# A change to a kernel

A Trainium2 kernel in raw Bass. Each change is traced through the code before it is run; then its result is given, and at the end why.

## The inputs

From the reference program:

~~~python
D_MODEL = 1024
BATCH = 1
SEQ = 512
DEPTH = 1
D_POOL = D_MODEL // 2
POOL_WINDOWS = (2, 4, 8, 16)
N_POOL_GROUPS = len(POOL_WINDOWS)
POOL_GROUP_DIM = D_POOL // N_POOL_GROUPS
V_HEAD_DIM = 64
N_HEADS = (D_MODEL // 2) // V_HEAD_DIM
D_ATTN = N_HEADS * V_HEAD_DIM
D_MIX = D_POOL + D_ATTN
QK_NOPE_DIM = 64
QK_ROPE_DIM = 32
QK_DIM = QK_NOPE_DIM + QK_ROPE_DIM
Q_LORA_RANK = D_MODEL // 4
KV_LORA_RANK = D_MODEL // 8
ROPE_THETA = 10000.0
Q_BLOCK = 128
D_IN_PROJ = D_POOL + Q_LORA_RANK + KV_LORA_RANK + QK_ROPE_DIM
N_EXPERTS = 32
TOP_K = 4
D_EXPERT = D_MODEL
SWIGLU_ALPHA = 1.702
SWIGLU_LIMIT = 7.0
MOE_BLOCK = 128
RMS_EPS = 1e-6
H_A = 4
DK_A = 128
DV_A = 128
W_A = H_A * DV_A
CONV_W = 4
CHUNK = 64
H_B = 4
R_KV = 128
DV_B = 128
W_B = H_B * DV_B
H_IDX = 8
D_IDX = 64
TOPK_MAX = 256
N_BUCKETS = 32
MAX_EXACT = 16
MAX_DIST = 128
EPS = 1e-6
SPLITS = (3 * W_A, W_A, H_A, H_A, H_B * R_KV, R_KV, W_B, H_IDX * D_IDX, D_IDX, H_IDX)
D_IN = 3792
def setup_inputs(seed=0):
    out = dict(first_inputs(seed))
    for name, value in second_inputs(seed + 1).items():
        if name != "x":
            out[name + "_2"] = value
    return out
def setup_inputs(seed=0):
    import zlib
    import numpy as np
    out = dict(_drawn_inputs(seed))
    spreads = {}
    factors = {'b_gate_up': 8.0,
     'b_down': 8.0,
     'b_ada_2': 4.433,
     'g_gdn_2': 14.35,
     'g_kv_2': 8.0,
     'rel_bias_2': 2.917,
     'g_post_2': 3.882}
    for name, (base, spread) in spreads.items():
        noise = np.random.default_rng([zlib.crc32(name.encode()), seed]).standard_normal(out[name].shape)
        drawn = base * np.exp(spread * noise) if base else spread * noise
        out[name] = __import__('jax').numpy.asarray(drawn.astype(out[name].dtype))
    for name, factor in factors.items():
        out[name] = (out[name] * factor).astype(out[name].dtype)
    return out
~~~

## The kernel

This version passes the check below. Parts that the changes do not touch are left out, as marked.

~~~python
import math
from contextlib import ExitStack
import numpy as np
import concourse.bass as bass
from concourse import mybir
P = 128
F32, BF16, F16 = mybir.dt.float32, mybir.dt.bfloat16, mybir.dt.float16
F32R = mybir.dt.float32r
I32, U32 = mybir.dt.int32, mybir.dt.uint32
ALU = mybir.AluOpType
ACT = mybir.ActivationFunctionType
AX = mybir.AxisListType.X
S, D = 512, 1024
T, KT = S // P, D // P
# ... lines 15 to 21 left out
E, TOPK, DE = 32, 4, 1024
ALPHA, LIMIT = 1.702, 7.0
MAX_EXTRA = 16
CHUNKS = 12
SUM_BANKS = (2, 3, 1, 0, 4, 5, 6, 7)
# ... lines 27 to 32 stand in the diff
D_IN2 = 3792
CONV = 4
KEEP = 128
BUCKETS = 32
GROUPS2 = (3208, 0, 512, 1024, 1536, 2696, 2056)
# ... lines 38 to 53 left out
def constants():
    c = np.zeros((P, NCON), np.float32)
    p = np.arange(P)
    part, free = p[:, None], p[None, :]
    def put(name, value, n):
        c[:, CON[name]:CON[name] + n] = value
    put("ident", part == free, P)
    put("ones", 1.0, P)
    put("upper", part <= free, P)
    put("strict", part < free, P)
    put("negmask", np.where(free <= part, 0.0, NEG), P)
    put("iota", free, P)
    put("token", part + P * np.arange(T)[None, :], T)
# ... lines 67 to 75 left out
    levels[:, 7 * P:8 * P] = part + free == P - 1
    levels[:, 8 * P:] = np.where(part <= free, 0.0, NEG)
    for n in range(7):
        b = 1 << n
        same = part // (2 * b) == free // (2 * b)
        put_at = same & (part % (2 * b) < b) & (free % (2 * b) >= b)
# ... lines 82 to 108 left out
RING = CHUNKS * 2048
REST = 28632
LINE = 128
PARTS_AT = (REST - 2 * (PARTS - EARLY) * 2048) // LINE * LINE
PARTS_END = PARTS_AT + 2 * (PARTS - EARLY) * 2048
def build(nc, a, out):
    with ExitStack() as ctx:
        sems, stages = {}, []
        def sig(name):
            if name not in sems:
                sems[name] = nc.alloc_semaphore(f"{name}_{len(stages)}")
            return sems[name]
        def retire(kept=""):
            done = [n for n in sems if not (kept and n.startswith(kept))]
            nc.clear_and_free_semaphores([sems.pop(n) for n in done])
            nc.all_engine_barrier()
            stages.append(len(done))
        ring = ctx.enter_context(nc.sbuf_tensor("ring", [P, RING], F32))
        rest = ctx.enter_context(nc.sbuf_tensor("rest", [P, REST], F32))
        base = {"ring": nc.sbuf_base - 4 * (RING + REST), "rest": nc.sbuf_base - 4 * REST}
        def rounded(name, where, at, n):
            return nc.alloc_sbuf_tensor_at(name, [P, n], F32R, offset=base[where] + 4 * at)[:]
        assert RAW + 2 * EARLY == CHUNKS
        places = [("ring", at) for at in range(RAW * 2048, RING, 2048)]
        places += [("rest", at) for at in range(PARTS_AT, PARTS_END, 2048)]
        parts = [rounded(f"part{n}", where, at, 2048) for n, (where, at) in enumerate(places)]
        hi = parts[0:EARLY] + parts[2 * EARLY:EARLY + PARTS]
        lo = parts[EARLY:2 * EARLY] + parts[EARLY + PARTS:]
        bank = [ctx.enter_context(nc.psum_tensor(f"bank{n}", [P, 512], F32)) for n in range(8)]
        keep = Place(rest, 0, REST)
        m = {"hi": hi, "lo": lo, "ring": ring, "rest": rest, "rounded": rounded, "bank": bank, "sig": sig}
        m["results"] = [ring[:, at + n * D:at + (n + 1) * D] for at in (RAW * 2048, (RAW + EARLY) * 2048) for n in range(4)]
        m["hT"] = ring[:, 12288:16384].rearrange("p (k n) -> p k n", k=KT)
        m["xg"] = ring[:, 20480:24576].rearrange("p (t d) -> p t d", t=T)
        m["x"] = keep.take(T, D)
# ... lines 144 to 147 left out
        m["gate_row"] = keep.take(D)
# ... lines 149 to 152 left out
        m["slot"] = keep.take(T, E + 2)
        m["gates"] = keep.take(T, TOPK)
        m["dest"] = keep.take(T, TOPK, dt=I32)
        m["extra"] = keep.take(4 * MAX_EXTRA)
        m["extra_i"] = keep.take(2 * MAX_EXTRA + 2, dt=I32)
        m["first_free"] = keep.at
# ... lines 159 to 171 stand in the diff
def con(m, name, n, parts=P):
    return m["con"][0:parts, CON[name]:CON[name] + n]
def col(m, name, n=0, parts=P):
    at = VEC[name] + n
# ... lines 176 to 187 left out
def first_block(nc, a, m):
    sig, bank, ring, rest, x = m["sig"], m["bank"], m["ring"], m["rest"], m["x"]
    keep = Place(rest, m["first_free"], REST)
# ... lines 191 to 194 left out
    xn = head.take(T, D)
# ... lines 196 to 204 left out
    late = Place(rest, keep.at, REST)
    acc, w_ada = late.take(3 * D), late.take(2, 3 * D)
# ... lines 207 to 216 left out
    gate_sum = rest[:, keep.at - 2 * S:keep.at].rearrange("p (a b) -> p a b", a=2)
# ... lines 218 to 224 left out
    h2 = rest[:, keep.at - 2 * GROUPS * S:keep.at].rearrange("p (t d) -> p t d", t=T)
    h2T = mixT
    hT_hi = [m["rounded"](f"A_hT_hi{n}", "ring", 2048 * n, 2048).rearrange("p (k n) -> p k n", k=4) for n in range(2)]
    hT_lo = [m["rounded"](f"A_hT_lo{n}", "rest", at, 2048).rearrange("p (k n) -> p k n", k=4) for n, at in enumerate((parts_at, at_y))]
    u_lo = m["rounded"]("A_w_lo", "ring", 8 * 2048, KT * D_IN1).rearrange("p (k n) -> p k n", k=KT)[:, :, 0:D_POOL]
    u_hi = m["rounded"]("A_w_hi", "ring", 6 * 2048, KT * D_POOL).rearrange("p (k n) -> p k n", k=KT)
    g_ffn = keep.take(D)
    w_router, b_router = keep.take(KT, E), keep.take(E)
    pa, pb = keep.take(S), keep.take(S)
    b_ada_row = rest[:, keep.at - 2 * S:keep.at]
# ... lines 235 to 254 left out
    room = Place(rest, m["room"][0], m["room"][1])
# ... lines 256 to 258 left out
    hot, hot2 = (room.take(T * TOPK, E) for _ in range(2))
# ... lines 260 to 274 left out
    with nc.Block() as block:
        @block.sync
        def _(sp):
            sp.dma_start(m["con"], a["constants"]).then_inc(sig("con_loaded"), 16)
            for t in range(T):
                sp.dma_start(x[:, t, :], a["x"][0, t * P:(t + 1) * P, :]).then_inc(sig(f"x_loaded{t}"), 16)
            rows = [("g_attn", a["g_attn_norm"].rearrange("l (r q) -> (l r) q", q=P)),
# ... lines 282 to 289 left out
                    ("b_ada", a["b_ada_2"][:, 0:2 * D].rearrange("l (r q) -> (l r) q", q=P)),
# ... lines 291 to 293 left out
            for name, src in rows:
                sp.dma_start(vec[VEC[name]:VEC[name] + src.shape[0], :], src).then_inc(sig("vec_loaded"), 16)
# ... lines 296 to 300 left out
            for k in range(2):
                src = a["w_q_b"][0, k * P:(k + 1) * P, :].rearrange("p (h c) -> p h c", h=H1)
                sp.dma_start(w_q[:, k, :].rearrange("p (h c) -> p h c", h=H1), src[:, :, 0:NOPE]).then_inc(sig("w_q_loaded"), 16)
                sp.dma_start(w_qr[:, k, :].rearrange("p (h c) -> p h c", h=H1), src[:, :, NOPE:QK]).then_inc(sig("w_q_loaded"), 16)
            src = a["w_kv_b"][0].rearrange("p (h c) -> p h c", h=H1)
            sp.dma_start(w_k.rearrange("p (h c) -> p h c", h=H1), src[:, :, 0:NOPE]).then_inc(sig("w_kv_loaded"), 16)
            sp.dma_start(w_v.rearrange("p (h c) -> p h c", h=H1), src[:, :, NOPE:P]).then_inc(sig("w_kv_loaded"), 16)
# ... lines 308 to 319 left out
            sp.dma_start(b_ada_row, a["b_ada_2"][:, 2 * D:3 * D].partition_broadcast(P)).then_inc(sig("b_ada2_loaded"), 16)
# ... lines 321 to 323 left out
            for k in range(2, KT):
                sp.wait_ge(sig("ada_added"), k - 1)
                sp.dma_start(w_ada[:, k % 2, :], a["w_ada_2"][0, k * P:(k + 1) * P, :]).then_inc(sig(f"w_ada_loaded{k % 2}"), 16)
                if k >= 3 and k - 3 < RAW:
                    load_chunk(sp, a, m, 0, k - 3, k - 3)
# ... lines 329 to 334 stand in the diff
            sp.wait_ge(sig("h2_stored"), 16 * T)
        @block.gpsimd
        def _(pool):
            chain = Chain(pool, link_p)
# ... lines 339 to 343 left out
            for k in range(2):
                src = w_qr[:, k, :].rearrange("p (h c) -> p h c", h=H1)
                dst = w_swap[:, k, :].rearrange("p (h c) -> p h c", h=H1)
                nc.gpsimd.tensor_copy(dst[:, :, 0:16], src[:, :, 16:32])
                ins = nc.gpsimd.tensor_copy(dst[:, :, 16:32], src[:, :, 0:16])
            ins.then_inc(sig("w_swap_ready"), 1)
            for g in range(GROUPS):
# ... lines 351 to 363 left out
                nc.gpsimd.tensor_tensor(pa, pa, uT[:, g, :], ALU.subtract).then_inc(sig("pool_diff"), 1)
# ... lines 365 to 370 left out
            for t in range(T):
# ... lines 372 to 374 left out
                chain.link(nc.gpsimd.tensor_scalar(xv[:, c1], xv[:, c1], 1.0 / D, EPS, ALU.mult, ALU.add))
# ... lines 376 to 382 left out
            gather_rows(pool, m, f).then_inc(sig("rows_loaded"), 16)
        @block.scalar
        def _(act):
            chain = Chain(act, link_a)
            for t in range(T):
                act.wait_ge(sig(f"x_loaded{t}"), 16)
# ... lines 389 to 482 left out
            def first_hi(c):
                act.wait_ge(sig(f"chunk_loaded{c}"), 16)
                nc.scalar.activation(m["hi"][c], ring[:, c * 2048:(c + 1) * 2048], ACT.Copy).then_inc(sig("first_hi"), 1)
# ... lines 486 to 517 left out
        def _(pe):
# ... lines 519 to 549 left out
            def project_u(g):
# ... lines 551 to 558 left out
                for k in range(KT):
                    for w, h in ((u_hi, hT_hi), (u_lo, hT_hi), (u_hi, hT_lo)):
                        ins = nc.tensor.matmul(bank[2 + g % 2][:], w[:, k, o], h[k // 4][:, k % 4, :], start=(k == 0 and h is hT_hi and w is u_hi), stop=(k == KT - 1 and h is hT_lo))
# ... lines 562 to 719 left out
            for c in range(2):
                nc.tensor.matmul(bank[(3, 1)[c]][:], ones, acc[:, 2 * D + c * 512:2 * D + (c + 1) * 512], start=True, stop=True).then_inc(sig("gate_summed"), 1)
# ... lines 722 to 740 left out
        def _(dve):
# ... lines 742 to 756 left out
            variance(0, ssv, ss, D)
# ... lines 758 to 776 left out
            for dst, quarter in ((ang, 0.25), (turn, 0.0)):
                chain.link(V.tensor_scalar(var, tmp, 1.0 / two_pi, quarter, ALU.mult, ALU.add))
                chain.link(V.tensor_scalar(var, var, big, None, ALU.add))
                chain.link(V.tensor_scalar(var, var, big, None, ALU.subtract))
                chain.link(V.scalar_tensor_tensor(out=dst, in0=var, scalar=-c1, in1=tmp, op0=ALU.mult, op1=ALU.add))
                chain.link(V.scalar_tensor_tensor(out=dst, in0=var, scalar=-c2, in1=dst, op0=ALU.mult, op1=ALU.add))
                chain.link(V.scalar_tensor_tensor(out=dst, in0=var, scalar=-c3, in1=dst, op0=ALU.mult, op1=ALU.add))
                chain.link(V.tensor_scalar(dst, dst, quarter * two_pi, math.pi - 1e-6, ALU.add, ALU.min))
                chain.link(V.tensor_scalar(dst, dst, -(math.pi - 1e-6), None, ALU.max))
            dve.sem_inc(sig("angles_ready"), 1)
            for n in range(2):
# ... lines 788 to 790 left out
                V.tensor_tensor(hT_lo[n], hT[:, 4 * n:4 * n + 4, :], hT_hi[n].bitcast(F32), ALU.subtract).then_inc(sig("A_hT_lo"), 1)
            for n in range(2):
                k = slice(4 * n, 4 * n + 4)
                dve.wait_ge(sig("A_w_hi"), n + 1)
                V.tensor_tensor(u_lo[:, k, :], w_in[:, k, 0:D_POOL], u_hi[:, k, :].bitcast(F32), ALU.subtract).then_inc(sig("A_w_lo"), 1)
# ... lines 796 to 885 left out
            def first_lo(c):
                dve.wait_ge(sig("first_hi"), c + 1)
                dve.wait_ge(sig("out_done"), 2 * T)
                V.tensor_tensor(m["lo"][c], ring[:, c * 2048:(c + 1) * 2048], m["hi"][c].bitcast(F32), ALU.subtract).then_inc(sig("first_lo"), 1)
# ... lines 890 to 900 left out
            V.tensor_tensor(b_rem[0:96, :], b_raw[0:96, :], b_gu[0:96, :], ALU.subtract).then_inc(sig("b_rem0"), 1)
# ... lines 902 to 904 left out
            V.tensor_tensor(b_rem[64:96, :], b_rem[64:96, :], b_gu[64:96, :], ALU.subtract).then_inc(sig("b_rem1"), 1)
# ... lines 906 to 913 left out
            chain.link(V.memset(m["slot"], -1.0))
# ... lines 915 to 924 left out
            V.tensor_tensor(m["gates"], best[:, :, 0:TOPK], spread(best[:, :, 0], TOPK), ALU.subtract).then_inc(sig("best_ready"), 1)
            chain.link(V.tensor_copy(place_k.rearrange("p (t k) -> p t k", t=T), place_i[:, :, 0:TOPK]))
            chain.link(V.tensor_tensor(hot, repeat(con(m, "iota", E), T * TOPK), spread(place_k, E), ALU.is_equal))
# ... lines 928 to 934 left out
            chain.link(V.tensor_scalar(m["slot"][:, :, 0:E], logits, -1.0, None, ALU.add))
            for t in range(T):
                ins = V.tensor_scalar(list_hot[:, t, :], con(m, "iota", P), m["slot"][:, t, 0:1], None, ALU.is_equal)
# ... lines 938 to 944 left out
            chain.link(V.tensor_tensor(m["gates"], m["gates"], spread(ginv, TOPK), ALU.mult))
# ... lines 946 to 961 left out
            chain.link(V.tensor_tensor(m["gate_row"], gate, m["gate_row"], ALU.mult))
            dve.wait_ge(sig("gateT_turned"), 1)
            V.tensor_copy(gateT.rearrange("p t n -> p (t n)"), bank[5][0:E, :])
def spread(ap, n):
# ... lines 966 to 978 stand in the diff
        half, k = c // 4, 2 * (c % 4)
        w = a["w_gate_up"][0, e].rearrange("(k p) (g n) -> p k g n", p=P, g=2)
        dst = dst.rearrange("p (k g n) -> p k g n", k=2, g=2)
        for q in range(2):
            sp.dma_start(dst[:, q], w[:, k + q, :, half * 512:(half + 1) * 512]).then_inc(m["sig"](f"X_chunk_loaded{c}"), 16)
    else:
        k = 2 * (c - 8)
        w = a["w_down"][0, e].rearrange("(k p) n -> p k n", p=P)
        dst = dst.rearrange("p (k n) -> p k n", k=2)
        for q in range(2):
            sp.dma_start(dst[:, q], w[:, k + q, :]).then_inc(m["sig"](f"X_chunk_loaded{c}"), 16)
# ... lines 990 to 995 left out
def store_routes(nc, m, chain):
    V, f = nc.vector, m["f"]
    kept, work, by_choice, place_k = f["kept"], f["work"], f["by_choice"], f["place_k"]
    slot, gates = m["slot"][:, :, 0:E], m["gates"].rearrange("p t k -> p (t k)")
    choices = by_choice.rearrange("p t k e -> p (t k) e")
    chain.link(V.tensor_scalar(kept, slot, float(P - 1), None, ALU.is_le))
    chain.link(V.memset(kept[:, :, E - 1], 0.0))
    chain.link(V.scalar_tensor_tensor(out=work, in0=slot, scalar=1.0, in1=repeat(con(m, "base0", E), T), op0=ALU.add, op1=ALU.add))
    chain.link(V.tensor_tensor(work, work, kept, ALU.mult))
    chain.link(V.tensor_tensor(choices, repeat(con(m, "iota", E), T * TOPK), spread(place_k, E), ALU.is_equal))
    for t in range(T):
        ins = V.tensor_tensor(by_choice[:, t], by_choice[:, t], repeat(work[:, t, :], TOPK), ALU.mult)
# ... lines 1008 to 1012 left out
    chain.link(V.tensor_scalar(place_k, place_k, 1.0, 0.0, ALU.subtract, ALU.max))
    return V.tensor_copy(m["dest"].rearrange("p t k -> p (t k)"), place_k)
def store_extra_blocks(nc, m, chain):
    P_, f = nc.gpsimd, m["f"]
    le, upto, ej, bj = f["by_block"], f["upto"], f["ej"], f["bj"]
    def ended():
        chain.link(P_.tensor_tensor(le, repeat(upto, MAX_EXTRA), spread(con(m, "iota16", MAX_EXTRA), E), ALU.subtract))
# ... lines 1020 to 1027 left out
    chain.link(P_.tensor_tensor(bj, con(m, "iota16", MAX_EXTRA), bj, ALU.subtract))
    chain.link(P_.tensor_scalar(m["extra"][:, 0:MAX_EXTRA], bj, 1.0, float(P), ALU.add, ALU.mult))
    return P_.tensor_copy(m["extra_i"][:, MAX_EXTRA:MAX_EXTRA + 1], upto[:, E - 1:E])
def expert_places(m, keep):
    f = {}
    def pair(name):
# ... lines 1034 to 1036 left out
        for n, part in enumerate(("_hi", "_lo")):
            f[name + part] = m["rounded"](name + part, "rest", at + n * D, D).rearrange("p (k n) -> p k n", k=KT)
# ... lines 1039 to 1043 left out
    f["xg"] = keep.take(D)
    m["room"] = (keep.at, keep.at + 2 * D)
# ... lines 1046 to 1051 left out
    f["y"] = keep.take(D)
    f["spare"] = keep.take(1)
    f["total"], f["place_k"], f["extra"], f["upto"] = keep.take(T, E), keep.take(T * TOPK), keep.take(E), keep.take(E)
    f["ej"], f["bj"] = keep.take(MAX_EXTRA), keep.take(MAX_EXTRA)
    f["kept"], f["work"] = (f["hot"].rearrange("p t n -> p (t n)").bitcast(F32)[:, n * T * E:(n + 1) * T * E].rearrange("p (t e) -> p t e", t=T) for n in range(2))
    f["by_choice"] = f["xg"][:, 0:T * TOPK * E].rearrange("p (t k e) -> p t k e", t=T, k=TOPK)
# ... lines 1058 to 1064 left out
    f["xn"] = [m["rest"][:, m["room"][0] + n * D:m["room"][0] + (n + 1) * D] for n in reversed(range(T))]
    return f
def experts(nc, a, m):
    sig, bank, ring = m["sig"], m["bank"], m["ring"]
    f = m["f"]
    ident, iota = con(m, "ident", P), con(m, "iota", P)
    b_gu, pick = m["b_gu"], m["pick"]
    hot, xg, xT_hi, xT_lo, sigm, up, act_, actT_hi, actT_lo, y = (
        f[n] for n in ("hot", "xg", "xT_hi", "xT_lo", "sigm", "up", "act", "actT_hi", "actT_lo", "y"))
# ... lines 1074 to 1081 stand in the diff
        eng.wait_ge(sig("lo_ready"), CHUNKS * i + c + 1)
    def wait_used(eng, i, c):
        eng.wait_ge(sig("chunk_used"), CHUNKS * i + c + 1)
    def flat(ap, h):
        return ap[:, 4 * h:4 * h + 4, :].rearrange("p k n -> p (k n)")
    with nc.Block() as block:
        @block.sync
        def _(sp):
            sp.sem_inc(sig("y_stored"), 16)
            for c in range(FIRST, EARLY):
                wait_lo(sp, 0, c)
                load_chunk(sp, a, m, 0, RAW + c, c)
            sp.dma_start(m["b_down"], a["b_down"][0]).then_inc(sig("b_down_loaded"), 16)
# ... lines 1095 to 1122 stand in the diff
            for n in range(T * TOPK):
                sp.wait_ge(sig(f"result_loaded{n}"), 16)
            for n in range(3):
                wait_lo(sp, E, 8 + n)
# ... lines 1127 to 1130 left out
        def _(pool):
            chain = Chain(pool, sig("B_pool_own"))
            chain.link(nc.gpsimd.memset(m["half"], -0.5))
            def gather(e):
                pool.wait_ge(sig("index_ready"), e + 1)
                pool.wait_ge(sig("rows_turned"), e)
                gather_rows(pool, m, f).then_inc(sig("rows_loaded"), 16)
            gather(1)
            with pool.Fori(1, E) as e:
# ... lines 1140 to 1142 left out
                gather_rows(pool, m, f).then_inc(sig("rows_loaded"), 16)
            pool.wait_ge(sig("rows_loaded"), 16 * (E + 1))
# ... lines 1145 to 1149 left out
            for n in range(T * TOPK):
                if n >= 8:
                    if n - 8 in BY_TENSOR:
                        pool.wait_ge(sig("last_summed"), 2 * ((n - 8) // TOPK) + 2)
                    else:
                        pool.wait_ge(sig("combined"), BY_VECTOR.index(n - 8) + 1)
                pool.indirect_dma_start(out=m["results"][n % 8], out_offset=None, in_=m["y_dram"],
                                        in_offset=bass.IndirectOffsetOnAxis(ap=m["dest"][:, n // TOPK, n % TOPK:n % TOPK + 1].bitcast(U32), axis=0)).then_inc(sig(f"result_loaded{n}"), 16)
# ... lines 1158 to 1161 left out
            pool_scale_x(nc, pool, m, chain, "").then_inc(sig("x_scaled"), 1)
            extra_pool(nc, pool, m, n_extra)
        @block.scalar
        def _(act):
# ... lines 1166 to 1175 stand in the diff
                    nc.scalar.activation(flat(xT_hi, h), bank[5 - h][:], ACT.Copy).then_inc(sig(f"xT_hi{h}"), 1)
            def copy_act(n):
                for h in range(2):
                    act.wait_ge(sig(f"act_turned{h}"), n)
# ... lines 1180 to 1184 left out
            def copy_y(i):
                wait_used(act, i, CHUNKS - 1)
                act.wait_ge(sig("y_stored"), 16 * i)
                nc.scalar.activation(y[:, 0:512], bank[6][:], ACT.Copy)
                nc.scalar.activation(y[:, 512:D], bank[7][:], ACT.Copy).then_inc(sig("y_ready"), 1)
            def turn(i):
                nc.scalar.activation(spare[0:1, 0:1], con(m, "ident", 1)[0:1], ACT.Sigmoid)
                for c in (6, 7):
                    make_hi(i, c, i + 1, (i, c - PARTS))
# ... lines 1194 to 1206 stand in the diff
            nc.scalar.activation(spare[0:1, 0:1], con(m, "ident", 1)[0:1], ACT.Sigmoid)
            make_hi(0, 6, 1, (0, 2))
            make_hi(0, 7, 1, (0, 3), counts=1 + 4)
            make_hi(1, 0, 2, (0, 0))
            make_hi(1, 1, 2, (0, 1))
            make_hi(1, 2, 2, (0, 6))
            sigmoid(0)
            copy_rows(2)
            make_hi(1, 3, 2, (0, 7))
            make_hi(1, 4, 2, (0, 4))
            make_hi(1, 5, 2, (0, 5))
# ... lines 1218 to 1221 left out
            for c in (6, 7):
                make_hi(i, c, i + 1, (i, c - PARTS))
            copy_act(i)
            for c in (8, 9, 10):
                make_hi(i, c, i, (i, c - PARTS))
            act.wait_ge(sig("routes_ready"), 1)
            for j, n in enumerate(BY_TENSOR):
                ins = nc.scalar.activation(f["gate_diag"][:, j, :], ident, ACT.Copy, scale=m["gates"][:, n // TOPK, n % TOPK:n % TOPK + 1])
            ins.then_inc(sig("diag_ready"), 1)
            make_hi(i, 11, i, (i, 11 - PARTS), counts=1 + 8)
            sigmoid(i)
            make_hi(E, 8, E, (i, 8))
            act.wait_ge(sig("act_turned0"), E)
            nc.scalar.activation(flat(actT_hi, 0), bank[4][:], ACT.Copy).then_inc(sig("actT_hi0"), 1)
            make_hi(E, 9, E, (i, 9))
# ... lines 1237 to 1239 left out
            make_hi(E, 10, E, (i, 10))
            make_hi(E, 11, E, (i, 11))
# ... lines 1242 to 1258 left out
        def _(pe):
# ... lines 1260 to 1263 left out
            def turn_rows(n):
                pe.wait_ge(sig("rows_loaded"), 16 * n)
# ... lines 1266 to 1275 left out
            def gate_up(i, c, counts=1):
                wait_lo(pe, i, c)
                w_hi, w_lo = hi[part(i, c)], lo[part(i, c)]
# ... lines 1279 to 1281 left out
                ins.then_inc(sig("chunk_used"), counts)
            def down(i, c, counts=1):
                wait_lo(pe, i, c)
                w_hi, w_lo = (w[c % PARTS].rearrange("p (k n) -> p k n", k=2) for w in (hi, lo))
# ... lines 1286 to 1290 left out
                ins.then_inc(sig("chunk_used"), counts)
# ... lines 1292 to 1294 left out
            def gate_ups(i, before=None, more=True, counts=1):
# ... lines 1296 to 1299 left out
                if before is not None:
# ... lines 1301 to 1312 left out
                gate_up(i, 7, counts=counts)
# ... lines 1314 to 1333 left out
            gate_ups(0, counts=1 + 4)
            turn_rows(2)
            with pe.Fori(1, E - 1) as i:
# ... lines 1337 to 1342 left out
                for c in range(8, CHUNKS):
# ... lines 1344 to 1355 left out
            down(i, 11, counts=1 + 8)
# ... lines 1357 to 1362 left out
            for c in range(8, CHUNKS):
# ... lines 1364 to 1366 left out
            def last_rows(n):
# ... lines 1368 to 1370 left out
                alone = not [r for r in BY_TENSOR if r // TOPK == t]
# ... lines 1372 to 1374 left out
            def result_rows(t):
                rows = [r for r in BY_TENSOR if r // TOPK == t]
# ... lines 1377 to 1400 left out
        def _(dve):
            chain = Chain(dve, sig("B_vector_own"))
            V = nc.vector
            dve.sem_inc(sig("lo_ready"), FIRST)
            dve.sem_inc(sig("hot_ready"), 1)
# ... lines 1406 to 1412 stand in the diff
                ins.then_inc(sig("hot_ready"), 1)
# ... lines 1414 to 1429 stand in the diff
            def rows_lo(n):
                for h in range(2):
                    dve.wait_ge(sig(f"xT_hi{h}"), n)
                    V.tensor_tensor(flat(xT_lo, h), bank[5 - h][:], flat(xT_hi, h).bitcast(F32), ALU.subtract).then_inc(sig(f"xT_lo{h}"), 1)
            def act_lo(h, n):
# ... lines 1435 to 1443 stand in the diff
                    make_lo(i, c)
# ... lines 1445 to 1453 stand in the diff
            list_of(1)
            dve.wait_ge(sig("rows_loaded"), 16)
            index(2)
            rows_lo(1)
            for c in range(FIRST, PARTS):
                make_lo(0, c)
            make_lo(0, 6)
            make_lo(0, 7, counts=1 + 4)
            list_of(2)
            for c in (0, 1):
# ... lines 1464 to 1470 stand in the diff
                turn(i)
            i = E - 1
            for c in (6, 7):
                make_lo(i, c)
# ... lines 1475 to 1478 left out
            dve.wait_ge(sig("rows_loaded"), 16 * (E + 1))
            store_routes(nc, m, chain).then_inc(sig("routes_ready"), 1)
            dve.wait_ge(sig("routes_ready"), 1)
            for t in range(T):
                ins = V.tensor_scalar(f["hot_gate"][:, t, :], iota, m["slot"][:, t, E - 1:E], f["total"][:, t, E - 1:E], ALU.is_equal, ALU.mult)
            ins.then_inc(sig("last_hot"), 1)
            for c in (8, 9, 10):
# ... lines 1486 to 1492 stand in the diff
            act_lo(1, E)
            for c in (10, 11):
                make_lo(E, c)
# ... lines 1496 to 1501 stand in the diff
                V.scalar_tensor_tensor(out=x[:, t, :], in0=m["results"][n % 8], scalar=m["gates"][:, t, n % TOPK:n % TOPK + 1], in1=x[:, t, :], op0=ALU.mult, op1=ALU.add).then_inc(sig("combined"), 1)
            def add_sums(t):
                dve.wait_ge(sig("combined"), len([n for n in BY_VECTOR if n // TOPK <= t]))
                for c in range(2):
# ... lines 1506 to 1513 left out
            for t in range(T):
                for n in BY_VECTOR:
                    if n // TOPK == t:
# ... lines 1517 to 1533 left out
    sig, A, xn, c = m["sig"], nc.scalar, m["f"]["xn"], slice(t, t + 1)
# ... lines 1535 to 1539 left out
def dve_scale_at(nc, dve, m, chain, pre, t):
    sig, V, c = m["sig"], nc.vector, slice(t, t + 1)
    dve.wait_ge(sig(pre + "squares"), 2 * t + 2)
    chain.link(V.scalar_tensor_tensor(out=m["scale_at"][:, c], in0=m["square_x"][:, c], scalar=EPS, in1=m["square_xg"][:, c], op0=ALU.mult, op1=ALU.add))
    V.tensor_scalar(m["scale_at"][:, c], m["scale_at"][:, c], 1.0 / D, EPS * EPS, ALU.mult, ALU.add).then_inc(sig(pre + "scale_at"), 1)
def pool_root(nc, pool, m, pre, t):
    sig, c = m["sig"], slice(t, t + 1)
    pool.wait_ge(sig(pre + "scale_at"), t + 1)
    nc.gpsimd.tensor_tensor(m["scale_xn"][:, c], m["scale_at"][:, c], m["half"], ALU.pow).then_inc(sig(pre + "scale_xn"), 1)
def pool_scale_x(nc, pool, m, chain, pre):
    pool.wait_ge(m["sig"](pre + "scale_at"), T)
    chain.link(nc.gpsimd.tensor_scalar(m["var_x"], m["square_x"], 1.0 / D, EPS, ALU.mult, ALU.add))
    return nc.gpsimd.tensor_tensor(m["scale_x"], m["var_x"], m["half"].broadcast_to([P, T]), ALU.pow)
def act_scaled(nc, act, m, pre, t):
    sig = m["sig"]
# ... lines 1555 to 1558 left out
    sig = m["sig"]
# ... lines 1560 to 1562 left out
    sig, xn = m["sig"], m["f"]["xn"]
# ... lines 1564 to 1582 left out
def load_columns(sp, a, m, n):
    at = GROUPS2[n // 2] + 256 * (n % 2)
    dst = m["ring"][:, (n % 3) * 2048:(n % 3 + 1) * 2048].rearrange("p (k n) -> p k n", k=KT)
    return sp.dma_start(dst, a["w_in_2"][0, :, at:at + 256].rearrange("(k p) n -> p k n", p=P))
# ... lines 1587 to 1591 left out
def wait_all_else(eng, m):
    sig = m["sig"]
# ... lines 1594 to 1597 left out
    for n in range(T * TOPK):
        eng.wait_ge(sig(f"result_loaded{n}"), 16)
def extra_sync(nc, sp, a, m, n):
    sig, f = m["sig"], m["f"]
    with sp.If(n > 0):
# ... lines 1603 to 1605 left out
        with sp.Fori(0, n) as j:
            sp.wait_ge(sig("X_down_done"), j + 1)
            e = extra_expert(sp, m, j)
            for c in range(CHUNKS):
# ... lines 1610 to 1615 left out
    sig, f = m["sig"], m["f"]
# ... lines 1617 to 1625 left out
def extra_act(nc, act, m, n):
    sig, bank, f = m["sig"], m["bank"], m["f"]
    xT, gate, sigm, actT, y, hot_gateT = (f[name] for name in ("xT", "gate", "sigm", "actT", "y", "hot_gateT"))
    act.sem_inc(sig("X_y_ready"), 1)
    with act.If(n > 0):
        wait_all_else(act, m)
        with act.Fori(0, n) as j:
# ... lines 1633 to 1644 left out
            nc.scalar.activation(y[:, 512:D], bank[7][:], ACT.Copy).then_inc(sig("X_y_ready"), 1)
# ... lines 1646 to 1655 left out
    sig, bank, ring, f, ident = m["sig"], m["bank"], m["ring"], m["f"], con(m, "ident", P)
# ... lines 1657 to 1714 left out
def extra_dve(nc, dve, m, n):
    sig, bank, f, iota, x = m["sig"], m["bank"], m["f"], con(m, "iota", P), m["x"]
    hot, gate, sigm, up, act_, hot_gate = (f[name] for name in ("hot", "gate", "sigm", "up", "act", "hot_gate"))
    V = nc.vector
    dve.sem_inc(sig("X_blocks_summed"), 1)
    with dve.If(n > 0):
        wait_all_else(dve, m)
        with dve.Fori(0, n) as j:
            e = extra_expert(dve, m, j)
            for t in range(T):
                ins = V.tensor_scalar(hot[:, t, :], iota, m["extra"][:, bass.ds(j, 1)], m["slot"][:, t, bass.ds(e, 1)], ALU.add, ALU.is_equal)
# ... lines 1726 to 1760 left out
def second_block(nc, a, m, out):
    sig, bank, ring, rest, x = m["sig"], m["bank"], m["ring"], m["rest"], m["x"]
# ... lines 1763 to 1783 left out
    w_out = back.take(KT, D)
    keep = Place(rest, m["first_free"], REST)
    keep.take(4 * D + LINE)
    at_tables = keep.align(LINE)
    w_small = keep.take(KT, 208)
    tables = Place(rest, keep.at - KT * 208, keep.at)
# ... lines 1790 to 1794 left out
    over_rows = Place(rest, m["first_free"], m["first_free"] + 4 * D + LINE)
    q_bT = over_rows.take(HB, S)
    over_rows.align(LINE)
    hT_hi = [part.rearrange("p (k n) -> p k n", k=4) for part in (m["rounded"]("hT_hi0", "rest", over_rows.at, 2048), m["rounded"]("hT_hi1", "ring", RING - 2048, 2048))]
# ... lines 1799 to 1811 left out
    hT_lo = [part.rearrange("p (k n) -> p k n", k=4) for part in (m["rounded"]("hT_lo0", "ring", 5 * 2048, 2048), m["rounded"]("hT_lo1", "rest", hT_lo_at, 2048))]
# ... lines 1813 to 1855 left out
    with nc.Block() as block:
        @block.sync
        def _(sp):
# ... lines 1859 to 1872 left out
            for h in range(HB):
                src = bass.AP(m["bias_dram"].tensor, h * (S + P), [[1, P], [1, S]])
                sp.dma_start(bias[:, h, :], src).then_inc(sig("bias_loaded"), 16)
# ... lines 1876 to 1943 left out
        def _(act):
# ... lines 1945 to 1949 left out
            def make_hi(n):
                act.wait_ge(sig(f"slot_loaded{n % 3}"), 16 * (n // 3 + 1))
                if n >= 2:
                    act.wait_ge(sig("tile_done"), tiles_before(n - 1))
                A.activation(w_hi[n % 2], halves[n % 3], ACT.Copy).then_inc(sig("w_hi_ready"), 1)
# ... lines 1955 to 1974 left out
            for t in range(T):
                src = bank[6 + t // 3][:, (t % 3) * 144 + 16:(t % 3) * 144 + 144]
# ... lines 1977 to 2029 left out
            for n in range(12):
                i = 17 + n
                act.wait_ge(sig("tile_done"), i + 1)
                dst = (z_a, z_b, q_bT)[n // 4][:, n % 4, :]
                if n == 0:
                    act.wait_ge(sig("bias_stored"), 16)
                A.activation(dst, bank[i % 2][:], ACT.Copy).then_inc(sig("tile_read"), 1)
                if n % 2 and 10 + n // 2 < 2 * len(GROUPS2):
                    make_hi(10 + n // 2)
                if n < 8:
# ... lines 2040 to 2043 left out
                    A.activation(square[:, n % 2, :], dst, ACT.Sigmoid).then_inc(sig("z_sigm"), 1)
# ... lines 2045 to 2464 left out
        def _(dve):
# ... lines 2466 to 2469 left out
            def make_lo(n):
                dve.wait_ge(sig("w_hi_ready"), n + 1)
                V.tensor_tensor(w_lo[n % 3], halves[n % 3], w_hi[n % 2].bitcast(F32), ALU.subtract).then_inc(sig("w_lo_ready"), 1)
            V.memset(half, -0.5).then_inc(sig("half_ready"), 1)
            for n in range(2):
                dve.wait_ge(sig("hT_hi_ready"), n + 1)
                V.tensor_tensor(hT_lo[n], hT[:, 4 * n:4 * n + 4, :], hT_hi[n].bitcast(F32), ALU.subtract).then_inc(sig("hT_lo_ready"), 1)
# ... lines 2477 to 2485 left out
            for q in range(T):
                src = bank[6 + q // 3][:, (q % 3) * 144 + 16:(q % 3) * 144 + 144]
# ... lines 2488 to 2562 left out
            for n in range(8):
                dst = (z_a, z_b)[n // 4][:, n % 4, :]
# ... lines 2565 to 2584 left out
            V.tensor_tensor(egl, total, gc, ALU.subtract).then_inc(sig("gc_ready"), 1)
# ... lines 2586 to 2611 left out
            for t in range(T):
                one = repeat(ident, HA)
                dve.wait_ge(sig("joined"), t + 1)
                V.tensor_tensor(inverse[:, t], one, heads(2 + t % 2), ALU.subtract).then_inc(sig("inverse_step"), 1)
            def step(i):
                n, t = i // T, i % T
                dve.wait_ge(sig("joined"), i + 1)
                if n < 6:
                    dve.wait_ge(sig("inverse_step"), i - T + 1)
                    V.tensor_tensor(inverse[:, t], inverse[:, t], heads(2 + i % 2), ALU.subtract).then_inc(sig("inverse_step"), 1)
                else:
                    V.tensor_tensor(inverseT[:, t], inverseT[:, t], heads(4 + i % 2), ALU.subtract).then_inc(sig("inverseT_last"), 1)
# ... lines 2624 to 2638 left out
            def gate_b(t):
                dve.wait_ge(sig("uv_done"), t + 1)
                dve.wait_ge(sig("z_ready"), 8)
                gated = z_b[:, :, t * P:(t + 1) * P]
                V.tensor_tensor(gated, heads(1), gated, ALU.mult).then_inc(sig("b_gated"), 1)
            for i in range(T, 7 * T + 1):
# ... lines 2645 to 2653 left out
                if j in (N_B + 1, N_B + 3):
                    n = (j - N_B) // 2
                    dve.wait_ge(sig("w_out_hi_ready"), n + 1)
                    V.tensor_tensor(w_out_lo[:, 2 * n:2 * n + 2, :], w_out[:, 2 + 2 * n:4 + 2 * n, :], w_out_hi[:, 2 * n:2 * n + 2, :].bitcast(F32), ALU.subtract).then_inc(sig("w_out_lo_ready"), 1)
                if j == N_B + 5:
                    dve.wait_ge(sig("mix_hi_ready"), 1)
                    V.tensor_tensor(mix_lo, z_b, mix_hi.bitcast(F32), ALU.subtract).then_inc(sig("mix_lo_ready"), 1)
# ... lines 2661 to 2663 left out
            def delta_values(t):
                dve.wait_ge(sig("u_ready"), t + 1)
                dve.wait_ge(sig("ws_done"), t)
                V.tensor_tensor(v_new[t], u_sb[:, t], heads(0), ALU.subtract).then_inc(sig("v_new_ready"), 1)
# ... lines 2668 to 2687 left out
            def lo_of_row(n):
                k = DELTA_ROWS[n]
                dve.wait_ge(sig("delta_hi_ready"), n + 1)
                V.tensor_tensor(delta_lo[k], w_out_rows(k), delta_hi[k].bitcast(F32), ALU.subtract).then_inc(sig("delta_lo_ready"), 1)
            def lo_of_delta(t):
                dve.wait_ge(sig("mixT_hi_ready"), t + 1)
                o = slice(t * P, (t + 1) * P)
                V.tensor_tensor(mixT_lo[:, :, o], mixT[:, :, o], mixT_hi[t].bitcast(F32), ALU.subtract).then_inc(sig("mixT_lo_ready"), 1)
# ... lines 2696 to 2725 left out
            for t in range(T):
# ... lines 2727 to 2729 left out
                V.tensor_scalar(ssv[:, c1], ss[:, c1], 1.0 / D, EPS, ALU.mult, ALU.add).then_inc(sig("post_var"), 1)
                dve.wait_ge(sig("post_root"), t + 1)
                for c in range(2):
                    o = slice(c * 512, (c + 1) * 512)
                    part = (inv, tmp)[c]
# ... lines 2735 to 2740 left out
    sig, bank = m["sig"], m["bank"]
# ... lines 2742 to 2777 left out
~~~

## The check

Each version is built for the chip and then run in the instruction-level simulator with its race detector on. The run must end, and the outputs must be finite and agree with the reference within bounds. A version can fail by a data race, a semaphore race, a deadlock, NaN or inf, wrong values, a read of memory that it has not written, or a refusal by the build. The simulator fills memory that was never written with NaN and refuses most reads of bytes that still belong to an earlier tile. The race detector takes semaphore waits and drains, with what follows from them, as order. Queue order serves between TensorE's matmuls and transposes, except in the row-tile case below; on another engine it does not order a compute instruction's write after an earlier compute instruction's read, whatever the distance. It also counts as data races, when nothing orders them, two engines on one PSUM bank and 32-partition quadrant, reads included; two matmuls from different row tiles of one tiling mode into one bank and quadrant; and two Pool instructions in which different Q7 cores both read or both write the same 16 partitions, the cores being counted from each operand's start partition. A wait on an engine's compute instruction covers its earlier compute instructions. Most reads of SBUF or PSUM bytes last written under another tensor's name are refused, padding included.

## Change 1, to the kernel above

~~~diff
--- before.py
+++ after.py
@@ -27,6 +27,7 @@
 BY_TENSOR = (10, 11, 12, 14, 15)
 BY_VECTOR = tuple(n for n in range(16) if n not in BY_TENSOR)
 RAW, PARTS = 4, 6
+SLOTS = 6
 EARLY = 4
 FIRST = 2
 HA, HB, HI, DI = 4, 4, 8, 64
@@ -159,13 +160,14 @@
         m["gateT"] = keep.take(T, P, parts=E)
         m["b_down"] = keep.take(D, parts=E)
         m["free"] = keep.at
+        m["x_dram"] = nc.dram_tensor("x_rows", [S, D], F32, kind="Internal").ap()
         m["h2_dram"] = nc.dram_tensor("h2_rows", [S, D], F32, kind="Internal").ap()
         m["y_dram"] = nc.dram_tensor("expert_rows", [(E - 1) * P, D], F32, kind="Internal").ap()
         m["bias_dram"] = nc.dram_tensor("bias_by_distance", [HB, S + P], F32, kind="Internal").ap()
         m["late_end"] = m["first_free"] + 9 * D
         m["f"] = expert_places(m, Place(rest, m["free"], PARTS_AT))
         first_block(nc, a, m)
-        retire(("chunk_loaded", "rows_loaded"))
+        retire(("chunk_loaded", "rows_loaded", "x_stored"))
         experts(nc, a, m)
         retire("slot_loaded")
         second_block(nc, a, m, out)
@@ -329,6 +331,7 @@
             for t in range(T):
                 sp.wait_ge(sig("h2_ready"), t + 1)
                 sp.dma_start(m["h2_dram"][t * P:(t + 1) * P, :], h2[:, t, :]).then_inc(sig("h2_stored"), 16)
+                sp.dma_start(m["x_dram"][t * P:(t + 1) * P, :], x[:, t, :]).then_inc(sig("x_stored"), 16)
             for c in range(FIRST):
                 sp.wait_ge(sig("first_lo"), c + 1)
                 load_chunk(sp, a, m, 0, RAW + c, c)
@@ -966,13 +969,17 @@
     return ap.unsqueeze(len(ap.shape)).broadcast_to(list(ap.shape) + [n])
 def repeat(ap, n):
     return ap.unsqueeze(1).broadcast_to([ap.shape[0], n] + list(ap.shape[1:]))
-def load_chunk(sp, a, m, e, c, slot):
-    dst = m["ring"][0:P, slot * 2048:(slot + 1) * 2048]
+def raw_slot(m, n):
+    if n < RAW:
+        return m["ring"][:, n * 2048:(n + 1) * 2048]
+    return m["rest"][:, (n - RAW) * 2048:(n - RAW + 1) * 2048]
+def load_chunk(sp, a, m, e, c, slot, name="chunk_loaded"):
+    dst = raw_slot(m, slot)
     if c < 8:
         src = a["w_gate_up"][0, e].rearrange("(k p) n -> p k n", p=P)[:, c, :]
     else:
         src = a["w_down"][0, e].rearrange("(k p q) n -> p k (q n)", p=P, q=2)[:, c - 8, :]
-    sp.dma_start(dst, src).then_inc(m["sig"](f"chunk_loaded{c}"), 16)
+    sp.dma_start(dst, src).then_inc(m["sig"](f"{name}{c}"), 16)
 def load_extra_chunk(sp, a, m, e, c):
     dst = m["ring"][0:P, c * 2048:(c + 1) * 2048]
     if c < 8:
@@ -1074,8 +1081,10 @@
     spare = f["spare"]
     hi, lo = m["hi"], m["lo"]
     SIGM_MAX = float(np.float32(1.0 / (1.0 + math.exp(-ALPHA * LIMIT))))
-    def raw(c):
-        return ring[:, (c % RAW) * 2048:(c % RAW + 1) * 2048]
+    def raw(i, c):
+        if isinstance(i, int) and i in (0, E):
+            return raw_slot(m, c % RAW)
+        return raw_slot(m, c % SLOTS)
     def part(i, c):
         return c - 4 if isinstance(i, int) and i == 0 and c >= PARTS else c % PARTS
     def wait_lo(eng, i, c):
@@ -1095,28 +1104,36 @@
             def store_rows(e):
                 sp.wait_ge(sig("y_ready"), e + 3)
                 sp.dma_start(m["y_dram"][bass.ts(e, P), :], y).then_inc(sig("y_stored"), 16)
-            def rest_of_turn(i, store):
-                for c in range(RAW, CHUNKS):
-                    wait_lo(sp, i, c - RAW)
-                    load_chunk(sp, a, m, i if c < 8 else i - 1, c, c % RAW)
-                    if c == CHUNKS - 2 and store:
+            def rest_of_turn(i):
+                for c in range(SLOTS, CHUNKS):
+                    wait_lo(sp, i, c - SLOTS)
+                    load_chunk(sp, a, m, i if c < 8 else i - 1, c, c % SLOTS)
+            def next_turn(i, store=True):
+                for c in range(SLOTS):
+                    wait_lo(sp, i, c + CHUNKS - SLOTS)
+                    load_chunk(sp, a, m, i + 1, c, c)
+                    if c == 0 and store:
                         store_rows(i - 2)
-            def next_turn(i):
-                for c in range(RAW):
-                    wait_lo(sp, i, c + CHUNKS - RAW)
-                    load_chunk(sp, a, m, i + 1, c, c)
             for c in range(RAW):
                 wait_lo(sp, 0, c + 8 - RAW)
                 load_chunk(sp, a, m, 1, c, c)
-            rest_of_turn(1, False)
-            next_turn(1)
+            sp.wait_ge(sig("x_stored"), 16 * T)
+            for c in range(RAW, SLOTS):
+                load_chunk(sp, a, m, 1, c, c)
+            rest_of_turn(1)
+            next_turn(1, store=False)
             with sp.Fori(2, E - 1) as i:
-                rest_of_turn(i, True)
+                rest_of_turn(i)
                 next_turn(i)
-            rest_of_turn(E - 1, True)
+            rest_of_turn(E - 1)
             for c in range(8, CHUNKS):
-                wait_lo(sp, E - 1, c)
-                load_chunk(sp, a, m, E - 1, c, c % RAW)
+                wait_lo(sp, E - 1, c - 2)
+                load_chunk(sp, a, m, E - 1, c, c % RAW, "last_loaded")
+                if c == 8:
+                    store_rows(E - 3)
+            for t in range(T):
+                wait_lo(sp, E - 1, 10 + t // 2)
+                sp.dma_start(m["x"][:, t, :], m["x_dram"][t * P:(t + 1) * P, :]).then_inc(sig(f"x_loaded{t}"), 16)
             wait_used(sp, E - 1, 7)
             sp.dma_start(f["g_final"], a["g_final"].rearrange("(o n) -> o n", o=1).partition_broadcast(P)).then_inc(sig("g_final_loaded"), 16)
             store_rows(E - 2)
@@ -1166,10 +1183,13 @@
             act.sem_inc(sig("y_ready"), 2)
             act.sem_inc(sig("hi_ready"), EARLY)
             def make_hi(i, c, loads, free=None, counts=1):
-                act.wait_ge(sig(f"chunk_loaded{c}"), 16 * loads)
+                if isinstance(i, int) and i == E:
+                    act.wait_ge(sig(f"last_loaded{c}"), 16)
+                else:
+                    act.wait_ge(sig(f"chunk_loaded{c}"), 16 * loads)
                 if free is not None:
                     wait_used(act, *free)
-                nc.scalar.activation(hi[part(i, c)], raw(c), ACT.Copy).then_inc(sig("hi_ready"), counts)
+                nc.scalar.activation(hi[part(i, c)], raw(i, c), ACT.Copy).then_inc(sig("hi_ready"), counts)
             def copy_rows(n):
                 for h in range(2):
                     act.wait_ge(sig("rows_turned" if h else "rows_half0"), n)
@@ -1194,13 +1214,14 @@
                 copy_act(i)
                 for c in (8, 9, 10, 11):
                     make_hi(i, c, i, (i, c - PARTS))
-                for c in (0, 1):
-                    make_hi(i + 1, c, i + 2, (i, c + PARTS))
+                make_hi(i + 1, 0, i + 2, (i, PARTS))
                 sigmoid(i)
+                make_hi(i + 1, 1, i + 2, (i, 1 + PARTS))
                 copy_rows(i + 2)
-                for c in (2, 3, 4, 5):
+                for c in (2, 3, 4):
                     make_hi(i + 1, c, i + 2, (i, c + PARTS))
                 copy_y(i)
+                make_hi(i + 1, 5, i + 2, (i, 5 + PARTS))
             copy_rows(1)
             for c in range(EARLY, PARTS):
                 make_hi(0, c, 1)
@@ -1406,7 +1427,7 @@
             dve.sem_inc(sig("index_ready"), 1)
             def make_lo(i, c, counts=1):
                 dve.wait_ge(sig("hi_ready"), CHUNKS * i + c + 1)
-                V.tensor_tensor(lo[part(i, c)], raw(c), hi[part(i, c)].bitcast(F32), ALU.subtract).then_inc(sig("lo_ready"), counts)
+                V.tensor_tensor(lo[part(i, c)], raw(i, c), hi[part(i, c)].bitcast(F32), ALU.subtract).then_inc(sig("lo_ready"), counts)
             def list_of(e):
                 for t in range(T):
                     ins = V.tensor_scalar(hot[:, t, :], iota, m["slot"][:, t, bass.ds(e, 1)], None, ALU.is_equal)
@@ -1414,16 +1435,16 @@
             def index(n):
                 dve.wait_ge(sig("index_done"), n - 1)
                 V.tensor_copy(f["index"], bank[6][:, 0:1]).then_inc(sig("index_ready"), 1)
-            def activate(i, before_last=None):
+            def clip(i):
                 wait_used(dve, i, 7)
                 for h in range(2):
                     V.tensor_scalar(up[:, h, :], bank[2 + h][:], LIMIT + 1.0, 1.0 - LIMIT, ALU.min, ALU.max).then_inc(sig(f"clipped{h}"), 1)
+            def gated(i):
                 for h in range(2):
                     dve.wait_ge(sig(f"clipped{h}"), i + 1)
                     dve.wait_ge(sig(f"sigm_ready{h}"), i + 1)
                     V.scalar_tensor_tensor(out=up[:, h, :], in0=sigm[:, h, :], scalar=SIGM_MAX, in1=up[:, h, :], op0=ALU.min, op1=ALU.mult).then_inc(sig(f"gated{h}"), 1)
-                if before_last is not None:
-                    rows_lo(before_last)
+            def times_gate(i):
                 for h in range(2):
                     dve.wait_ge(sig(f"gated{h}"), i + 1)
                     V.scalar_tensor_tensor(out=act_[:, h, :], in0=bank[h][:], scalar=LIMIT, in1=up[:, h, :], op0=ALU.min, op1=ALU.mult).then_inc(sig(f"act_ready{h}"), 1)
@@ -1435,9 +1456,9 @@
                 dve.wait_ge(sig(f"actT_hi{h}"), n)
                 V.tensor_tensor(flat(actT_lo, h), bank[4 + h][:], flat(actT_hi, h).bitcast(F32), ALU.subtract).then_inc(sig(f"actT_lo{h}"), 1)
             def turn(i):
-                for c in (6, 7):
-                    make_lo(i, c)
+                make_lo(i, 6)
                 list_of(i + 2)
+                make_lo(i, 7)
                 act_lo(0, i)
                 act_lo(1, i)
                 for c in (8, 9, 10):
@@ -1445,9 +1466,11 @@
                 dve.wait_ge(sig("rows_loaded"), 16 * i + 32)
                 index(i + 3)
                 make_lo(i, 11)
-                for c in (0, 1):
-                    make_lo(i + 1, c)
-                activate(i)
+                clip(i)
+                make_lo(i + 1, 0)
+                gated(i)
+                make_lo(i + 1, 1)
+                times_gate(i)
                 rows_lo(i + 2)
                 for c in (2, 3, 4, 5):
                     make_lo(i + 1, c)
@@ -1464,7 +1487,10 @@
                 make_lo(1, c)
             dve.wait_ge(sig("rows_loaded"), 32)
             index(3)
-            activate(0, before_last=2)
+            clip(0)
+            gated(0)
+            rows_lo(2)
+            times_gate(0)
             for c in (2, 3, 4, 5):
                 make_lo(1, c)
             with dve.Fori(1, E - 1) as i:
@@ -1486,7 +1512,9 @@
                 make_lo(i, c)
             n_extra = extra_blocks(dve, m)
             make_lo(i, 11, counts=1 + 8)
-            activate(i)
+            clip(i)
+            gated(i)
+            times_gate(i)
             make_lo(E, 8)
             act_lo(0, E)
             make_lo(E, 9)
@@ -1496,6 +1524,8 @@
             x = m["x"]
             def add_row(n):
                 t, at = n // TOPK, BY_VECTOR.index(n)
+                if n % TOPK == 0:
+                    dve.wait_ge(sig(f"x_loaded{t}"), 16)
                 dve.wait_ge(sig(f"result_loaded{n}"), 16)
                 if n % TOPK:
                     dve.wait_ge(sig("combined"), at)
~~~

### Trace

1. The hunks in order.
- Constants: `SLOTS = 6` beside `RAW = 4`.
- `build`: new DRAM `x_dram` [512, 1024]; `retire` also keeps `x_stored`.
- First block, sync: four stores of `x` rows, counted on `x_stored`.
- `raw_slot`: slots 0 to 3 in `ring`, 4 and 5 in `rest[:, 0:4096]`. `load_chunk` takes a semaphore name.
- `raw(i, c)`: four slots for i = 0 and i = E, otherwise six.
- Sync in `experts`: six-slot loads, moved `store_rows`, `last_loaded8..11`, and four reloads of `x` on `x_loaded0..3`.
- ACT: new wait name for i = E; `make_hi` for chunks 1 and 5 moved.
- DVE: `activate` split into `clip`, `gated`, `times_gate`; `make_lo` moved; `add_row` gains a wait on `x_loaded{t}`.

2. Which bytes do slots 4 and 5 take? `keep = Place(rest, 0, REST)` and its first take is `m["x"] = keep.take(T, D)`, 4 * 1024 = 4096 floats from 0. Slot 4 is floats 0 to 2047 (x rows t = 0, 1). Slot 5 is 2048 to 4095 (t = 2, 3). They cover `x` exactly and no neighbour, so `x` is destroyed during the experts and must return from DRAM.

3. Is the save complete before the overwrite? Each store follows `sp.wait_ge(sig("h2_ready"), t + 1)`. The lines that raise `h2_ready` and last write `x` are left out. All stores count on `x_stored`, 4 * 16 = 64. `retire` tests `n.startswith(kept)`, which accepts a tuple, so the count survives the clear. The sync queue runs `sp.wait_ge(sig("x_stored"), 16 * T)` = 64 before loading chunks 4 and 5 of expert 1. The full total of four DMAs is awaited, and that wait closes the write after read.

4. Do the first loads overwrite unread chunks? Expert 0 uses c % 4. Loading (1, 0..3) waits on lo (0, 4..7), whose slots are 0..3. Slots 4 and 5 wait on the store. In `rest_of_turn(1)`, c = 6 goes to slot 0 after lo (1, 0), and c = 11 to slot 5 after lo (1, 5). `next_turn(1)` puts c = 0 in slot 0 after lo (1, 6), and c = 5 in slot 5 after lo (1, 11). `make_lo` waits on `hi_ready`, so lo also covers the ACT read. A middle trip i = 10 repeats these pairs, since 12 is a multiple of 6.

5. The last turn: `rest_of_turn(31)` places down chunks 8..11 of expert 30 in slots 2, 3, 4, 5. The final chunks of expert 31 go to c % 4 = 0, 1, 2, 3 after lo (31, 6), (31, 7), (31, 8), (31, 9), which used slots 0, 1, 2, 3. `raw(E, c)` reads c % 4, and i = E waits on `last_loaded{c}` at 16, the only increment under that name. Slots and names agree.

6. Can moving `store_rows` close a cycle? It waits for `y_ready` ≥ e + 3. The initial value is 2, and copy_y(i) brings it to i + 2. In `next_turn(i)`, e = i - 2 needs i + 1, produced by copy_y(i - 1) in the previous turn. copy_y(i) waits for `y_stored` 16 * i: one initial 16 plus stores 0..i-2, thus 16 * i. For i = 2: needs 32, given by store 0. In the loop i = 2..30 stores 0..28; then `store_rows(E - 3)` stores 29, needing 32, which copy_y(30) gives; then 30. Each row block is stored once, and the store is issued after lo (i, 6), which precedes copy_y(i) without depending on it.

7. Does the new ACT and DVE order block? ACT: hi (i, 11), hi (i+1, 0), sigmoid(i), hi (i+1, 1), rows, hi 2..4, copy_y, hi 5. DVE: lo (i, 11), clip, lo (i+1, 0), gated, lo (i+1, 1), times_gate, rows_lo, lo 2..5. `gated` needs the sigmoid, which comes after only hi (i+1, 0). That needs `chunk_used` (i, 6) and a load which waits on lo (i, 6). Lo 5 needs hi 5, placed after copy_y(i), which needs chunk (i, 11) used; PE's printed need for that is lo (i, 11), already made. No cycle appears in the printed lines; some PE lines are left out.

8. PSUM and the split of `activate`: `clip` reads banks 2 and 3, and `times_gate` reads banks 0 and 1 after `gated`, which waits for `sigm_ready`. The arithmetic order is the former one, and in turn 0 `rows_lo(2)` keeps its place. The moved `make_lo` touches SBUF only. No operand form is new.

9. The reload of `x`: it is issued on sync after `wait_lo(sp, E - 1, 10 + t // 2)`, so t = 0, 1 wait for lo (31, 10) in slot 4, and t = 2, 3 for lo (31, 11) in slot 5. The overwrite side is ordered. The increments are `x_loaded0..3`, 16 each, on names cleared by `retire` after the first block.

10. Who waits for each reload? The new wait in `add_row` is under `if n % TOPK == 0:`. `BY_TENSOR = (10, 11, 12, 14, 15)`, so `BY_VECTOR` = (0, ..., 9, 13). By tile: t = 0 calls 0, 1, 2, 3; t = 1 calls 4..7; t = 2 calls 8, 9; t = 3 calls only 13. Rows 0, 4 and 8 take the waits for t = 0, 1, 2. Row 12 belongs to TensorE, and 13 % 4 = 1, so `x_loaded3` is never awaited by `add_row`.

11. Can another wait cover row 13? Its waits are `result_loaded13` ≥ 16 and `combined` ≥ 10. The latter reaches rows 0..9, which carry `x_loaded0..2` only. `result_loaded13` comes from a Pool gather, which may follow the last `y_stored`. That store is issued on sync after the x reload, but the Trainium skill's DMA page says completion is not FIFO per issuing engine, so a later store that has landed does not prove an earlier load landed. `add_sums(t)` first waits on `combined`, and for t = 3 it follows the row. The left-out lines are unchanged, and nothing printed in the old `experts` raised `x_loaded`.

12. The consequence: `V.scalar_tensor_tensor(out=x[:, t, :], ..., in1=x[:, t, :])` with t = 3 reads and writes `rest[:, 3072:4096]` while the DMA into those bytes is unordered with it. In time the load will probably land first, being issued long before the sums, so the values may come out right. The detector judges by order, however, and the missing edge is there on every schedule.

13. Weighing: slots, save, chunk counts and y stores close. The one open place is the reload of `x` row block 3 against `add_row(13)`, a DMA write against a DVE read and write of the same SBUF bytes. The forecast is a data race. The remaining doubt is whether the detector derives an order from the later sync-queue store.

Verdict before the run: it fails with a data race (chance of passing: 9 in 100).

### Result

The version passed the check. It also gave the right result on a Trainium2 chip.

## Why change 1 passed

A near version failed with a semaphore race:

~~~text
SemaphoreRace: Activation (I-2783) waits for semaphore $105 chunk_loaded8_1 >= 496, which can be met by SP (I-2196) (incremented it to 496) and also by SP (I-2204) (incremented it to 512): on hardware the wait may pass after either.
~~~

From that version to this one:

~~~diff
--- before.py
+++ after.py
@@ -974,5 +974,5 @@
         return m["ring"][:, n * 2048:(n + 1) * 2048]
     return m["rest"][:, (n - RAW) * 2048:(n - RAW + 1) * 2048]
-def load_chunk(sp, a, m, e, c, slot):
+def load_chunk(sp, a, m, e, c, slot, name="chunk_loaded"):
     dst = raw_slot(m, slot)
     if c < 8:
@@ -980,5 +980,5 @@
     else:
         src = a["w_down"][0, e].rearrange("(k p q) n -> p k (q n)", p=P, q=2)[:, c - 8, :]
-    sp.dma_start(dst, src).then_inc(m["sig"](f"chunk_loaded{c}"), 16)
+    sp.dma_start(dst, src).then_inc(m["sig"](f"{name}{c}"), 16)
 def load_extra_chunk(sp, a, m, e, c):
     dst = m["ring"][0:P, c * 2048:(c + 1) * 2048]
@@ -1129,5 +1129,5 @@
             for c in range(8, CHUNKS):
                 wait_lo(sp, E - 1, c - 2)
-                load_chunk(sp, a, m, E - 1, c, c % RAW)
+                load_chunk(sp, a, m, E - 1, c, c % RAW, "last_loaded")
                 if c == 8:
                     store_rows(E - 3)
@@ -1184,5 +1184,8 @@
             act.sem_inc(sig("hi_ready"), EARLY)
             def make_hi(i, c, loads, free=None, counts=1):
-                act.wait_ge(sig(f"chunk_loaded{c}"), 16 * loads)
+                if isinstance(i, int) and i == E:
+                    act.wait_ge(sig(f"last_loaded{c}"), 16)
+                else:
+                    act.wait_ge(sig(f"chunk_loaded{c}"), 16 * loads)
                 if free is not None:
                     wait_used(act, *free)
~~~

The near version broke at the semaphore count of the last four down chunks. `make_hi(31, 8, 31, ...)` waits for `chunk_loaded8` at 16 * 31 = 496. The final load of chunk 8 waits only for `wait_lo(sp, E - 1, c - 2)`, that is lo (31, 6), which shows neither that the wait at 496 has passed nor that the load which brings the count to 496 has landed. Under one name its increment to 512 could meet that wait as well, which is the message about I-2196 and I-2204. Chunks 9 to 11 have the same pattern.

The kernel before the change used the same name, but `wait_lo(sp, E - 1, c)` put the final load behind lo (31, c), and so behind the ACT wait. Now `"last_loaded"` and `act.wait_ge(sig(f"last_loaded{c}"), 16)` give the final load its own count.

Row block 3 of `x` has no wait of its own. Its likely cover is the last `y_stored` increment, 16 + 31 * 16 = 512, from `store_rows(E - 2)`, issued after the reloads on sync. What would then decide is that each DMA engine's increment lands only after its earlier writes. A Pool wait on that count before the gathers is not printed, but the gathers read the stored rows.

The trace in hindsight. Step 11 went wrong, and step 12 built on it: "the missing edge is there on every schedule". It quoted "completion is not FIFO per issuing engine" without testing the condition. The Trainium skill's DMA page warns of a later k = 1 DMA. It also says that each engine's semaphore increment lands only after every earlier write from that SDMA engine, across queues. `sp.dma_start(m["y_dram"][bass.ts(e, P), :], y)` has 128 rows on both sides, so k = 16, and its full count covers the earlier reload on all 16 engines.

Step 10 is right that `add_row` never awaits `x_loaded3`. Step 5 ended with "Slots and names agree" without asking why a second name was needed. Counting the increments of chunk 8 under one name, 496 and then 512, would have shown that risk.

To carry over. When a deeper ring lets a load start before the previous load of the same chunk has been awaited, check that the two do not share a semaphore. Before calling an unawaited DMA a race, look for a full-count wait on a later DMA of the same queue that uses all 16 engines.
